# A change to a kernel

A Trainium2 kernel in raw Bass. Each change is traced through the code before it is run; then its result is given, and at the end why.

## The inputs

From the reference program:

~~~python
D_MODEL = 1024
BATCH = 1
SEQ = 256
DEPTH = 1
PLE_DIM = 256
D_CONF = D_MODEL // 2
D_SC = D_MODEL // 2
N_GROUPS_CONF = 8
N_GROUPS_SC = 8
CONF_KERNEL = 31
SC_KERNEL = 3
FFN_KERNEL = 3
D_FF = 2816
EPS = 1e-6
W_IN_COLS = 2 * D_CONF + 3 * D_SC + 2 * D_MODEL
HEAD_DIM = 64
SWA_Q_HEADS = 8
SWA_KV_HEADS = 2
SWA_GROUP = SWA_Q_HEADS // SWA_KV_HEADS
WINDOW = 128
DIFF_HEADS = 4
DIFF_V_DIM = 2 * HEAD_DIM
SWA_WIDTH = SWA_Q_HEADS * HEAD_DIM
DIFF_WIDTH = DIFF_HEADS * DIFF_V_DIM
MIX_WIDTH = SWA_WIDTH + DIFF_WIDTH
QA_COLS = SWA_Q_HEADS * HEAD_DIM
KA_COLS = SWA_KV_HEADS * HEAD_DIM
VA_COLS = SWA_KV_HEADS * HEAD_DIM
QB_COLS = DIFF_HEADS * 2 * HEAD_DIM
KB_COLS = DIFF_HEADS * 2 * HEAD_DIM
VB_COLS = DIFF_HEADS * DIFF_V_DIM
IN_COLS = QA_COLS + KA_COLS + VA_COLS + QB_COLS + KB_COLS + VB_COLS
Q_BLOCK = 128
D_FF_2 = 4 * D_MODEL
CONV_WIDTH = 3
_drawn_inputs = setup_inputs
def setup_inputs(seed=0):
    out = dict(first_inputs(seed))
    for name, value in second_inputs(seed + 1).items():
        if name != "x":
            out[name + "_2"] = value
    return out
def setup_inputs(seed=0):
    import zlib
    import numpy as np
    out = dict(_drawn_inputs(seed))
    spreads = {}
    factors = {'b_gate': 8.0,
     'ln_a_b': 4.768,
     'conv_f_b': 4.076,
     'g_ple': 5.335,
     'diff_lq1_2': 6.161,
     'diff_lk1_2': 5.218,
     'conv_b_2': 3.421,
     'diff_lq2_2': 64.0,
     'diff_lk2_2': 64.0}
    for name, (base, spread) in spreads.items():
        noise = np.random.default_rng([zlib.crc32(name.encode()), seed]).standard_normal(out[name].shape)
        drawn = base * np.exp(spread * noise) if base else spread * noise
        out[name] = __import__('jax').numpy.asarray(drawn.astype(out[name].dtype))
    for name, factor in factors.items():
        out[name] = (out[name] * factor).astype(out[name].dtype)
    return out
~~~

## The kernel

This version passes the check below. Parts that the changes do not touch are left out, as marked.

~~~python
import math
from contextlib import ExitStack
import numpy as np
import concourse.bass as bass
from concourse import mybir
P = 128
TOK = 256
D = 1024
DC = D // P
D_CONF = D_SC = 512
CK = D_CONF // P
TAPS_A, TAPS_B, TAPS_F = 31, 3, 3
# ... lines 13 to 16 left out
HALF = D // 2
HD = 64
# ... lines 19 to 33 left out
RING = 4
# ... lines 35 to 37 left out
RING_PAST = 32
# ... lines 39 to 64 left out
def make_steps():
# ... lines 66 to 68 left out
    for u, tile in enumerate(IN2_TILES):
        at = max(u, 2)
# ... lines 71 to 82 left out
    for i in range(5):
        at = 12 if i == 0 else 13 + 2 * i
# ... lines 85 to 111 left out
IN_DEFERRED = 8
# ... lines 113 to 199 left out
def build(nc, d):
    f32, f32r = mybir.dt.float32, mybir.dt.float32r
    ALU, ACT, AX = mybir.AluOpType, mybir.ActivationFunctionType, mybir.AxisListType
    ds = bass.ds
    with ExitStack() as ctx:
        sem = lambda name: ctx.enter_context(nc.semaphore(name))
        at = [(nc.sbuf_base + 31) // 32 * 32]
        def aligned(offset, size):
            step = 64 if size >= 1024 else 32
            return (offset + step - 1) // step * step
        def sb(name, shape, dt=f32, offset=None, past=0):
            size = 4 * math.prod(shape[1:])
            if offset is not None:
                return nc.alloc_sbuf_tensor_at(name, shape, dt, offset=offset)
            at[0] = aligned(at[0] - past, size) + past
            t = nc.alloc_sbuf_tensor_at(name, shape, dt, offset=at[0])
            at[0] += size
            return t
# ... lines 218 to 227 left out
        inv_ms = sb("inv_ms", [P, 2])
        rstd_in2 = sb("rstd_in2", [P, 2])
        rstd, post_rstd = sb("rstd", [P, 4]), sb("post_rstd", [P, 2])
        minus_half = sb("minus_half", [P, 8])
        o_ss = sb("o_ss", [P, 2, 2])
# ... lines 233 to 241 stand in the diff
        branch_at = aligned(at[0], 4 * DC * TOK)
        branch, o_gain = sb("branch", [P, DC, TOK]), sb("o_gain", [P, 2, D], offset=branch_at)
        h_hi = sb("h_hi", [P, DC, TOK], f32r)
        h_lo = sb("h_lo", [P, DC, TOK], f32r)
        h2_at = at[0]
        h2_hi, h2_lo = sb("h2_hi", [P, DC, TOK], f32r), sb("h2_lo", [P, DC, TOK], f32r)
        side_hi = [sb(f"side_hi{n}", [P, D], f32r, offset=h2_at + 4 * D * n) for n in range(2)]
        side_lo = [sb(f"side_lo{n}", [P, D], f32r, offset=h2_at + 4 * D * (2 + n)) for n in range(2)]
        X_tok = sb("X_tok", [P, 2, D], offset=h2_at)
        branch_tok = sb("branch_tok", [P, 2, D], offset=h2_at + 8 * D)
        src = [sb(f"src{i}", [P, TOK]) for i in range(2)]
        tmp = [sb(f"tmp{i}", [P, TOK]) for i in range(4)]
        sq_at = aligned(at[0], 4 * TOK)
        sq = [sb(f"sq{i}", [P, TOK], offset=sq_at + 4 * TOK * i) for i in range(SQ_RING)]
        at[0] = sq_at + 4 * TOK * SQ_RING
        sq_pair = [sb(f"sq_pair{i}", [P, 2 * TOK], offset=sq_at + 8 * TOK * i) for i in range(SQ_RING // 2)]
# ... lines 258 to 264 left out
        arena = at[0]
        def region(start):
            at_ = [start]
            def place(name, shape, dt=f32):
                size = 4 * math.prod(shape[1:])
                at_[0] = (at_[0] + 63) // 128 * 128 + 64 if dt == f32r else aligned(at_[0], size)
                t = sb(name, shape, dt, offset=at_[0])
# ... lines 272 to 285 left out
        p_raw = place("p_raw", [P, 2, TOK])
        lqk, lprod = place("lqk", [P, 4, HD]), place("lprod", [P, 2, HD])
        p_hi, p_lo = place("p_hi", [P, 2, TOK], f32r), place("p_lo", [P, 2, TOK], f32r)
# ... lines 289 to 303 left out
        bank = [ctx.enter_context(nc.psum_tensor(f"bank{i}", [P, 512], f32)) for i in range(8)]
# ... lines 305 to 314 left out
        def vcol(name, i):
            return vec[:, ds(COL[name] + i, 1)]
# ... lines 317 to 328 left out
        def in_tile(u):
            if u < IN_DEFERRED:
                return a_value[IN_VALUES.index(u)] if u in IN_VALUES else bank[IN_BANKS[u]][:, 0:TOK]
            return bank[slot(u)][:, 0:TOK]
        def s_tile(i):
# ... lines 334 to 341 stand in the diff
            if m < N_SWA:
                return ((0, P + 1), (PIECE, 3 * PIECE - 2))
            return ((0, P), (P, 3 * P))
        def pieces(m):
            step = PIECE if m < N_SWA else P
            return score[:, m % N_SWA, 0:3 * step].rearrange("p (n k) -> p n k", n=3)[:, :, 0:P]
        x_in = [sem(f"x_in{i}") for i in range(4)]
        g_first_in, ident_in, dist_in = sem("g_first_in"), sem("ident_in"), sem("dist_in")
        vec_in, const_in, p_in = sem("vec_in"), sem("const_in"), sem("p_in")
        raw_in = [sem(f"raw_in{i}") for i in range(RING)]
        hi_ready = sem("hi_ready")
# ... lines 353 to 359 stand in the diff
        sq_ready = sem("sq_ready")
        sum_ready = sem("sum_ready")
        pair_sum = sem("pair_sum")
        stat_ready = sem("stat_ready")
        ms_ready = sem("ms_ready")
# ... lines 365 to 419 left out
        def slot(u):
            return u % RING
        def on_side(u):
            return u - UNIT0["out2"] in OUT2_SIDE
        def hi_of(u):
            return side_hi[u - UNIT0["out2"] - OUT2_SIDE[0]] if on_side(u) else w_hi[slot(u)]
        def lo_of(u):
            return side_lo[u - UNIT0["out2"] - OUT2_SIDE[0]] if on_side(u) else w_lo[slot(u)]
# ... lines 428 to 433 left out
        def _(sp):
            def load(name, i, wait, col=0):
                s, n = wait
                if n is not None:
                    sp.wait_ge(lo_ready[s], n)
                sp.dma_start(raw[s][:, col:col + BLOCKS[name] * P],
                             d["w_" + name][ds(i, 1)].rearrange("a p n -> (a p) n")
                             ).then_inc(raw_in[s], 16)
            def load_x(n):
# ... lines 443 to 462 stand in the diff
                         .rearrange("p (c t) -> p c t", c=4)).then_inc(const_in, 16)
# ... lines 464 to 470 stand in the diff
                with sp.Fori(0, full, 1) as it:
                    for j in range(RING):
                        i = first + RING * it + j
                        load(name, i, (slot(base + first + j), it + (base + first + j) // RING),
                             first_col(base + first + j))
                for i in range(first + RING * full, units):
                    load(name, i, (slot(base + i), (base + i) // RING))
                if name == "gate":
                    sp.wait_ge(unit_done, UNIT0["gate"])
                    sp.dma_start(dist[:], d["dist"].rearrange("p (c t) -> p c t", c=2)
                                 ).then_inc(dist_in, 16)
                if name == "up2":
                    sp.wait_ge(h_lo_ready, DEFERRED0["up2"] + DC)
                    sp.wait_ge(sq_ready, SQ["up2", DC - 1])
                    sp.dma_start(post_gain[:], d["post_gain"].partition_broadcast(P)
                                 ).then_inc(post_gain_in, 16)
            for n in range(4):
                b, half = divmod(n, 2)
                sp.wait_ge(out_ready, n + 1)
                sp.dma_start(d["out"][ds(n, 1)].rearrange("a p n -> (a p) n"),
                             X_tok[:, b, o_cols(half)]).then_inc(stored, 16)
            sp.wait_ge(stored, 16 * 4)
        @block.gpsimd
        def _(pool):
            nc.gpsimd.memset(minus_half[:], -0.5).then_inc(pool_const, 1)
            pool.wait_ge(pool_const, 1)
            def rest_of_unit(u, it=0, blocks=None):
                if u < N_UNITS and on_pool(u):
                    s, n = slot(u), (blocks or unit_blocks(u)) * P
                    cols = slice(first_col(u), first_col(u) + n)
                    pool.wait_ge(hi_ready, RING * it + (u + 1))
                    nc.gpsimd.tensor_tensor(w_lo[s][:, cols], raw[s][:, cols],
                                            w_hi[s][:, cols].bitcast(f32), ALU.subtract
                                            ).then_inc(lo_ready[s], 1)
# ... lines 505 to 519 left out
            def fill_pads():
                pool.wait_ge(unit_done, UNIT0["gate"])
# ... lines 522 to 529 left out
            for u in range(1, UNIT0["b_out"] - 1):
                if u + LEAD in (5, 7, 9):
                    pool.wait_ge(lo_ready[slot(u + LEAD - 1)], (u + LEAD - 1) // RING + 1)
                rest_of_unit(u + LEAD)
                if u in (24, 26):
                    c = u // 2 - 12
                    pool.wait_ge(p_hi_ready, c + 1)
                    nc.gpsimd.tensor_tensor(p_lo[:, c, :], p_raw[:, c, :],
                                            p_hi[:, c, :].bitcast(f32), ALU.subtract
# ... lines 539 to 541 left out
            rest_of_unit(UNIT0["b_out"] - 1 + LEAD)
            rest_of_unit(UNIT0["b_out"] + LEAD)
            power("ln")
            for u in range(UNIT0["b_out"] + 1, UNIT0["o"]):
                rest_of_unit(u + LEAD)
            for c in range(DC):
                rest_of_unit(UNIT0["o"] + c + LEAD)
                add_square("up", c)
            for j in range(RING):
                rest_of_unit(UNIT0["up"] + j + LEAD)
# ... lines 552 to 600 left out
            for c in range(DC):
                if c > 0:
                    rest_of_unit(UNIT0["out2"] + c + LEAD)
# ... lines 604 to 612 left out
            for j in range(RING):
                u = UNIT0["up2"] + j + LEAD
                if j == 2:
                    pool.wait_ge(lo_ready[slot(u - 1)], (u - 1) // RING + 1)
                rest_of_unit(u)
                if j == 0:
                    power("up2")
            with pool.Fori(1, FC2 // 2, 1) as it:
                for j in range(RING):
                    rest_of_unit(UNIT0["up2"] + j + LEAD, it, 8)
            for c in range(DC):
                for r in range(4):
                    rest_of_unit(UNIT0["down2"] + 4 * c + r + LEAD)
# ... lines 626 to 630 left out
        def _(act):
            def round_unit(u, it=0, blocks=None):
                s, n = slot(u), (blocks or unit_blocks(u)) * P
                cols = slice(first_col(u), first_col(u) + n)
                act.wait_ge(raw_in[s], 16 * it + 16 * (u // RING + 1))
                if on_side(u):
                    act.wait_ge(unit_done, UNIT0["out2"])
                elif u >= RING:
                    act.wait_ge(unit_done, RING * it + (u - RING + 1))
                nc.scalar.activation(hi_of(u)[:, cols], raw[s][:, cols], ACT.Copy).then_inc(hi_ready, 1)
            def ahead(u):
                if u + LEAD < N_UNITS:
                    round_unit(u + LEAD)
            def square(name, c, source, scale=1.0):
# ... lines 645 to 651 left out
                elif (name, c) not in ADD:
                    if NORM.get(name, 0) > 0:
# ... lines 654 to 661 left out
            def gained(name, c, gain):
                nc.scalar.activation((h2_hi if name in ("in", "in2") else h_hi)[:, c, :],
                                     X[:, c, :], ACT.Copy, scale=gain).then_inc(h_hi_ready, 1)
# ... lines 665 to 668 left out
            def keep_scales(name, parts=1):
                act.wait_ge(rbc_ready, NORM[name] + 1)
                nc.scalar.activation(scales[:, 0:parts, :].rearrange("p s t -> p (s t)"),
                                     rbc_of(name)[:, 0:parts * TOK], ACT.Copy).then_inc(scales_ready, 1)
            def round_chunk(n, hi):
                act.wait_ge(src_ready, n + 1)
                nc.scalar.activation(hi, src[n % 2][:], ACT.Copy).then_inc(op_hi, 1)
            def load_table(function):
                nc.scalar.activation(unused, zeros, function)
            act.dma_start(g_first[:], d["vec"][:, COL["g_mix"]:COL["g_mix"] + DC]
                          ).then_inc(g_first_in, 16)
            act.wait_ge(memset_done, 1)
            load_table(ACT.Sigmoid)
            act.wait_ge(g_first_in, 16)
# ... lines 683 to 698 stand in the diff
                                     ACT.Square).then_inc(sq_ready, 2)
            for u in range(3):
                ahead(u)
            keep_scales("in")
            def gate_sigmoid(i):
                act.wait_ge(scaled, 2 * i + 2)
                nc.scalar.activation(ev[i][:], in_tile(2 * i + 1), ACT.Sigmoid).then_inc(sig_ready, 1)
            def round_in(c):
                round_chunk(CHUNK0["h_in"] + c, h_hi[:, c, :])
# ... lines 708 to 719 left out
            ahead(7)
            round_in(6)
            round_in(7)
            gate_sigmoid(2)
            gate_sigmoid(3)
# ... lines 725 to 735 stand in the diff
                    if r == 0 and i > 0:
                        round_s(i - 1)
                    if r == 0:
                        act.wait_ge(unit_done, u + 1)
                        act.wait_ge(pad_ready, i + 1)
                        nc.scalar.activation(ev[i][:], in_tile(u), ACT.Copy
                                             ).then_inc(sig_ready, 1)
            act.wait_ge(vec_in, 16)
            for n in range(2 * DC):
# ... lines 745 to 752 left out
                act.wait_ge(unit_done, u + 1)
                g, c, b = (gate_b, n, DC + n) if n < DC else (gate_a, n - DC, n - DC)
                nc.scalar.activation(g[:, c, :], in_tile(u), ACT.Sigmoid,
                                     bias=vcol("b_gate", b)).then_inc(gates_ready, 1)
            def keep_embedding(i):
                act.wait_ge(unit_done, UNIT0["ple"] + i + 1)
                nc.scalar.activation(branch[:, 2 * i:2 * i + 2, :].rearrange("p c t -> p (c t)"),
                                     bank[slot(TILE0["ple"] + i)][:], ACT.Copy
# ... lines 761 to 784 left out
            for i in range(4):
# ... lines 786 to 788 left out
                nc.scalar.activation(h2_hi[:, 2 * i:2 * i + 2, :].rearrange("p c t -> p (c t)"),
                                     bank[slot(TILE0["a_out"] + i)][:], ACT.Copy).then_inc(op_hi, 2)
# ... lines 791 to 793 left out
            def round_hidden(n0, j, q):
                act.wait_ge(src_ready, j + (SRC_BEFORE[n0] + 1))
                nc.scalar.activation(f_hi[:, ds(j, 1), :], src[q][:], ACT.Copy).then_inc(op_hi, 1)
# ... lines 797 to 799 left out
            def keep_x(b):
                act.wait_ge(xT_done, b + 1)
                for half in range(2):
                    nc.scalar.activation(X_tok[:, b, o_cols(half)], xT_ps[b][half][:], ACT.Copy
                                         ).then_inc(xT_kept, 1)
            def keep_branch_tok(b, half):
                act.wait_ge(branchT_done, b + 1)
                nc.scalar.activation(branch_tok[:, b, o_cols(half)], branch_ps[b][half][:], ACT.Copy,
                                     scale=post_rstd[:, b:b + 1]).then_inc(branchT_kept, 1)
            def feed_forward(name, it, value_conv, w, b, first=False, last_blocks=None, turn=0):
                base, n0 = UNIT0[name], FF_CHUNK0[name]
                per_pair = 2 if value_conv else 1
                for n in range(RING):
                    q, r = divmod(n, 2)
                    j = 2 * it + q
                    if not (first and n in (1, 2)):
                        round_unit(base + n + LEAD, it, last_blocks if n >= RING - LEAD else 8)
# ... lines 817 to 876 left out
            def copy_v(i):
# ... lines 878 to 880 left out
                nc.scalar.activation(to, bank[slot(IN2_TILE["v_T", i])][:, 0:TOK].rearrange(
                    "p (b n) -> p b n", b=2), ACT.Copy).then_inc(v_ready, 1)
# ... lines 883 to 905 left out
            def round_y(c):
                act.wait_ge(yT_done, (c // 2 * 2 + 2) if c < 4 else c + 1)
                nc.scalar.activation(y_hi[:, c, :], y_tile(c), ACT.Copy, scale=y_gain(c)).then_inc(op_hi, 1)
# ... lines 909 to 915 left out
            def scale_first(m):
                act.wait_ge(den_done, DEN[m])
                for b, (lo, hi) in enumerate(block_cols(m)):
                    nc.scalar.activation(score[:, m % N_SWA, lo:hi], score[:, m % N_SWA, lo:hi],
                                         ACT.Copy, scale=rden[:, m, b:b + 1]).then_inc(first_scaled, 1)
# ... lines 921 to 956 left out
            def keep_branch(name, norm, c, unit, gain):
                act.wait_ge(unit_done, unit + 1)
# ... lines 959 to 981 left out
            def o_squares(half, b):
                if b == 0:
                    act.wait_ge(half_done, half + 1)
                else:
                    act.wait_ge(unit_done, UNIT0["down2"] + 16 * (half + 1))
# ... lines 987 to 990 left out
            for r in range(32):
                ahead(UNIT0["down2"] + r)
# ... lines 993 to 1001 left out
        def _(dve):
            def rest_of_unit(u, it=0, blocks=None):
                if on_pool(u):
                    return
                s, n = slot(u), (blocks or unit_blocks(u)) * P
                cols = slice(first_col(u), first_col(u) + n)
                dve.wait_ge(hi_ready, RING * it + (u + 1))
                nc.vector.tensor_tensor(lo_of(u)[:, cols], raw[s][:, cols],
                                        hi_of(u)[:, cols].bitcast(f32), ALU.subtract
                                        ).then_inc(lo_ready[s], 1)
            def ahead(u):
                if u + LEAD < N_UNITS:
                    rest_of_unit(u + LEAD)
            def gained_rest(name, c, gain):
                hi, lo = (h2_hi, h2_lo) if name in ("in", "in2") else (h_hi, h_lo)
                dve.wait_ge(h_hi_ready, DEFERRED0[name] + c + 1)
                nc.vector.scalar_tensor_tensor(lo[:, c, :], X[:, c, :], gain,
                                               hi[:, c, :].bitcast(f32), ALU.mult, ALU.subtract
# ... lines 1020 to 1044 left out
            def scale_in(u):
                dve.wait_ge(unit_done, u + 1)
                if u == 0:
                    dve.wait_ge(scales_ready, SCALES["in"])
                nc.vector.tensor_tensor(in_tile(u), in_tile(u), scales[:, 0, :], ALU.mult
                                        ).then_inc(scaled, 1)
            def scale_tile(name, n, t, u, it=0, turn=0):
                dve.wait_ge(unit_done, RING * it + (u + 1))
# ... lines 1053 to 1059 left out
            def rest_of_chunk(n, hi, lo):
                dve.wait_ge(op_hi, n + 1)
                nc.vector.tensor_tensor(lo, src[n % 2][:], hi.bitcast(f32), ALU.subtract
                                        ).then_inc(op_lo, 1)
            nc.vector.memset(zeros, 0.0).then_inc(memset_done, 1)
            nc.vector.memset(ones_over[:, 0:P], 1.0 / D_CONF).then_inc(memset_done, 1)
            nc.vector.memset(ones_over[:, P:P + 1], 1.0 / D).then_inc(memset_done, 1)
# ... lines 1067 to 1086 stand in the diff
                    dve.wait_ge(sum_ready, ADD["in", 2 * n - 2])
                both = sumsq[:].rearrange("p s t -> p (s t)")
                nc.vector.tensor_tensor(both, sq_pair[n - 1][:], both, ALU.add).then_inc(sum_ready, 2)
            def conv_steps(first, last):
                for n in range(first, min(last, 2 * TAPS_A)):
# ... lines 1092 to 1113 left out
            def in_sources(first):
                for c in (first, first + 1):
                    n = CHUNK0["h_in"] + c
# ... lines 1117 to 1120 left out
            def in_rests(first):
                for c in (first, first + 1):
                    rest_of_chunk(CHUNK0["h_in"] + c, h_hi[:, c, :], h_lo[:, c, :])
            def pad_a(i):
                dve.wait_ge(sig_ready, i + 1)
                nc.vector.tensor_tensor(a_value[i], in_tile(2 * i), ev[i][:], ALU.mult
# ... lines 1127 to 1142 left out
            dve.wait_ge(src_ready, CHUNK0["h_in"] + DC)
# ... lines 1144 to 1152 left out
            def rest_s(i):
                dve.wait_ge(op_hi, CHUNK0["s"] + i + 1)
                nc.vector.tensor_tensor(s_lo[:, i, :], s_tile(i), s_hi[:, i, :].bitcast(f32),
                                        ALU.subtract).then_inc(op_lo, 1)
            for i in range(CK):
                for r in range(3):
                    u = 8 + 3 * i + r
                    ahead(u)
                    if r == 1:
                        dve.wait_ge(sig_ready, CK + i + 1)
                        dve.wait_ge(unit_done, u + 1)
                        nc.vector.tensor_tensor(cv_pad[:, i, TAPS_B - 1:], in_tile(u),
                                                ev[i][:], ALU.mult).then_inc(pad_ready, 1)
                    if r == 2:
                        dve.wait_ge(sconv_step, 3 * i + 3)
                        dve.wait_ge(unit_done, u + 1)
# ... lines 1169 to 1190 left out
            def gate_branch(i):
                dve.wait_ge(unit_done, UNIT0["b_out"] + i + 1)
# ... lines 1193 to 1198 left out
            for c in range(CK):
                nc.vector.tensor_tensor(conv[:, c, :], conv[:, c, :], rbc[:, 0:TOK],
                                        ALU.subtract).then_inc(ln_step, 1)
# ... lines 1202 to 1257 left out
            def gated(i):
                dve.wait_ge(unit_done, UNIT0["a_out"] + i + 1)
# ... lines 1260 to 1397 left out
            def copy_out(tile, unit):
                kind, i = tile
                source = bank[slot(IN2_TILE[tile])]
                dve.wait_ge(unit_done, UNIT0["in2"] + unit + 1)
# ... lines 1402 to 1583 left out
        def _(pe):
# ... lines 1585 to 1588 left out
            def unit_here(u, it=0):
                pe.wait_ge(lo_ready[slot(u)], it + (u // RING + 1))
            def products(ps, s, block0, ks, hi, lo, start, stop, ready=None, w=None):
                w_of = w or (w_hi[s], w_lo[s])
                for n, k in enumerate(ks):
                    if ready is not None:
                        pe.wait_ge(*ready(k))
                    b = block0 + n
                    wh, wl = (part[:, b * P:(b + 1) * P] for part in w_of)
                    nc.tensor.matmul(ps, wh, hi[:, k, :], start=start and n == 0, stop=False)
                    nc.tensor.matmul(ps, wh, lo[:, k, :], start=False, stop=False)
                    last = nc.tensor.matmul(ps, wl, hi[:, k, :], start=False,
                                            stop=stop and n == len(ks) - 1)
                return last
            def lagging(tiles, ks, hi, lo, hi_here, lo_here, start, stop):
                for k in list(ks) + [None]:
# ... lines 1605 to 1610 left out
                    if k != ks[0]:
                        behind = ks[-1] if k is None else k - 1
                        pe.wait_ge(*lo_here(behind))
                        for ps, s in tiles:
                            last = nc.tensor.matmul(ps, w_hi[s][:, behind * P:(behind + 1) * P],
                                                    lo[:, behind, :], start=False,
                                                    stop=stop and k is None)
                            if stop and k is None:
                                last.then_inc(unit_done, 1)
# ... lines 1620 to 1623 left out
            def chunk_ready(name):
                return lambda k: (op_lo, CHUNK0[name] + k + 1)
            def deferred_ready(name):
                return lambda k: (h_lo_ready, DEFERRED0[name] + k + 1)
            def mean_squares(name):
# ... lines 1629 to 1642 left out
                for n in range(len(parts)):
                    for b in range(2):
                        for k, part in enumerate(sums):
                            if part is last_sq and b == 0:
                                pe.wait_ge(sq_ready, SQ[parts[n], chunks - 1])
                            last = nc.tensor.matmul(stat_of(name)[:, 2 * n + b:2 * n + b + 1],
                                                    part[:, n, b * P:(b + 1) * P], col,
                                                    start=k == 0, stop=k == len(sums) - 1)
                last.then_inc(stat_ready, 1)
            def broadcast_rsqrt(name):
# ... lines 1653 to 1655 left out
                for n, values in enumerate(sources):
                    for b in range(2):
                        last = nc.tensor.transpose(
                            rbc_of(name)[:, (2 * n + b) * P:(2 * n + b + 1) * P],
                            values[:, b:b + 1].broadcast_to([P, P]), ident[:])
                last.then_inc(rbc_ready, 1)
            def plain_units(name, count, hi, lo, ready=None, norm=None, start=0):
                for i in range(start, count):
                    u, t = UNIT0[name] + i, TILE0[name] + i
                    unit_here(u)
                    bank_free(t)
                    products(bank[slot(t)][:, 0:TOK], slot(u), 0, range(DC), hi, lo, True, True,
                             ready if i == 0 else None).then_inc(unit_done, 1)
# ... lines 1669 to 1672 left out
            def first_pair(name, hi, lo, rounded, ready, norm=None, late=2):
                u, t = UNIT0[name], TILE0[name]
                tiles = [(bank[slot(t + n)][:, 0:TOK], slot(u + n)) for n in range(2)]
                for n, (ps, s) in enumerate(tiles):
                    unit_here(u + n)
                    bank_free(t + n)
                    products(ps, s, 0, range(DC - late), hi, lo, True, False,
                             ready if n == 0 else None)
                lagging(tiles, range(DC - late, DC), hi, lo, rounded, ready, False, True)
# ... lines 1682 to 1689 left out
            def rounded_first(u):
                ps = in_tile(u)
                for k in range(DC):
                    wh = w_hi[slot(u)][:, k * P:(k + 1) * P]
                    nc.tensor.matmul(ps, wh, h2_hi[:, k, :], start=k == 0, stop=False)
                    nc.tensor.matmul(ps, wh, h2_lo[:, k, :], start=False, stop=False)
                unit_here(u)
                for k in range(DC):
# ... lines 1698 to 1729 stand in the diff
                        pe.wait_ge(ident_in, 16)
                        broadcast_rsqrt("in")
                products(in_tile(u), slot(u), first, range(first, DC), hi, lo,
                         first == 0, True, ready).then_inc(unit_done, 1)
            with pe.Fori(0, 2, 1) as it:
                for n in range(RING):
                    unit_here(24 + n, it)
                    bank_free(24 + n, it, RING)
                    products(bank[slot(24 + n)][:, 0:TOK], slot(24 + n), 0, range(DC), h_hi, h_lo,
                             True, True).then_inc(unit_done, 1)
            for u in range(IN_STATIC, UNIT0["b_out"]):
                unit_here(u)
                bank_free(u)
                products(bank[slot(u)][:, 0:TOK], slot(u), 0, range(DC), h_hi, h_lo, True, True
                         ).then_inc(unit_done, 1)
                if u == LN_MEAN:
                    for c in range(CK):
                        if c == 0:
                            pe.wait_ge(conv_step, 4 * TAPS_A)
                        last = nc.tensor.matmul(rbc[:, 0:TOK], ones_over[:, 0:P], conv[:, c, :],
                                                start=c == 0, stop=c == CK - 1)
                    last.then_inc(mean_ready, 1)
            def paired_units(name, i, k, hi, lo, ready):
                u, t = UNIT0[name] + i, TILE0[name] + i
                unit_here(u)
                bank_free(t)
                for half in range(2):
                    last = products(bank[slot(t)][:, half * TOK:(half + 1) * TOK], slot(u), half * k,
                                    range(k), hi, lo, True, True,
                                    ready if i == 0 and half == 0 else None)
                last.then_inc(unit_done, 1)
            for i in range(4):
                paired_units("b_out", i, CK, s_hi, s_lo, chunk_ready("s"))
# ... lines 1763 to 1766 left out
            for i in range(4):
                paired_units("ple", i, 2, p_hi, p_lo, lambda k: (p_lo_ready, k + 1))
            for i in range(4):
                paired_units("a_out", i, CK, a_hi, a_lo, chunk_ready("a"))
            first_pair("o", h2_hi, h2_lo, chunk_rounded("mix"), chunk_ready("mix"), late=4)
            plain_units("o", DC, h2_hi, h2_lo, start=2)
            def up_units(it):
                for n in range(RING):
                    u, t = UNIT0["up"] + n, TILE0["up"] + n
                    unit_here(u, it)
                    bank_free(t + RING, it - 1, (4, 2)[n % 2])
                    products(bank[slot(t)][:, 0:TOK], slot(u), 0, range(DC), h_hi, h_lo, True, True
                             ).then_inc(unit_done, 1)
            first_pair("up", h_hi, h_lo, deferred_rounded("up"), deferred_ready("up"), norm="up")
            for n in (2, 3):
                u, t = UNIT0["up"] + n, TILE0["up"] + n
                unit_here(u)
                bank_free(t)
                products(bank[slot(t)][:, 0:TOK], slot(u), 0, range(DC), h_hi, h_lo, True, True
                         ).then_inc(unit_done, 1)
# ... lines 1787 to 1790 left out
            def down_tile(name, i, t, it, per_tile, ready=None):
                k = BLOCKS[name]
                for r in range(per_tile):
                    u = UNIT0[name] + per_tile * i + r
                    unit_here(u, it)
# ... lines 1796 to 1800 left out
                    products(bank[slot(t)][:, 0:TOK], slot(u), 0, range(k * r, k * r + k),
                             f_hi, f_lo, r == 0, r == per_tile - 1, ready).then_inc(unit_done, 1)
            for i in range(DC):
                down_tile("down", i, TILE0["down"] + i, 0, 2, chunk_ready("f") if i == 0 else None)
            plain_units("gate", DC, h_hi, h_lo, deferred_ready("gate"), "gate")
            def project(u):
                t = IN2_TILE[IN2_TILES[u]]
                unit_here(UNIT0["in2"] + u)
# ... lines 1809 to 1815 left out
                products(bank[slot(t)][:, 0:TOK], slot(UNIT0["in2"] + u), first, range(first, DC),
                         h2_hi, h2_lo, first == 0, True).then_inc(unit_done, 1)
            def transpose_v(i):
# ... lines 1819 to 1821 left out
                for b in range(2):
                    last = nc.tensor.transpose(bank[slot(t)][:, b * P:(b + 1) * P],
                                               v_T[i % 2][:, b * P:(b + 1) * P], ident[:])
                last.then_inc(vT_done, 1)
            def score_part(m, b):
# ... lines 1827 to 1833 left out
                cols = slice(0, P) if b == 0 else slice(P, 3 * P)
# ... lines 1835 to 1845 left out
            def transposes(m):
# ... lines 1847 to 1854 left out
                for n in range(3):
                    last = nc.tensor.transpose(probT_ps[:, n * P:(n + 1) * P], source[:, n, :],
                                               ident[:])
                last.then_inc(trans_done, 1)
            def value_product(m):
                kind, h = MAPS[m][:2] if m < N_SWA else ("diff", m - N_SWA)
                width = HD if kind == "swa" else P
                cols = slice(HD * (h // 4), HD * (h // 4) + HD) if kind == "swa" \
# ... lines 1863 to 1876 left out
            def y_transposes(c):
# ... lines 1878 to 1886 left out
                for b in range(2):
                    y = (y_a if c < 4 else y_b)[:, b, (c % 4) * P:(c % 4 + 1) * P]
                    last = nc.tensor.transpose(y_tile(c)[:, b * P:(b + 1) * P], y, ident[:])
                last.then_inc(yT_done, 1)
            def out2_part(i, first, end):
# ... lines 1892 to 1900 left out
                last = products(out2_tile(i), slot(u), first, range(first, end), y_hi, y_lo,
                                first == 0, end == DC, chunk_ready("y"), (hi_of(u), lo_of(u)))
                if end == DC:
                    last.then_inc(unit_done, 1)
# ... lines 1905 to 1934 left out
            def x_transposes(b):
                for c in range(DC):
                    last = nc.tensor.transpose(xT_ps[b][c // 4][:, c % 4 * P:(c % 4 + 1) * P],
                                               X[:, c, b * P:(b + 1) * P], ident[:])
                last.then_inc(xT_done, 1)
            def branch_transposes(b, first, end):
                for c in range(first, end):
                    last = nc.tensor.transpose(branch_ps[b][c // 4][:, c % 4 * P:(c % 4 + 1) * P],
                                               branch[:, c, b * P:(b + 1) * P], ident[:])
                if end == DC:
                    last.then_inc(branchT_done, 1)
# ... lines 1946 to 1963 left out
            for first, end in ((0, DC // 2), (DC // 2, DC)):
                last = products(ff_tile("up2", 3, 0), slot(u + 3), first, range(first, end),
# ... lines 1966 to 1968 left out
            last.then_inc(unit_done, 1)
            def up2_units(it, turn):
                for n in range(RING):
                    u, t = UNIT0["up2"] + n, TILE0["up2"] + n
                    unit_here(u, it)
# ... lines 1974 to 1977 left out
                    products(ff_tile("up2", n, turn), slot(u), 0, range(DC), h_hi, h_lo, True, True
                             ).then_inc(unit_done, 1)
# ... lines 1980 to 1983 left out
            def token_products(half, b, u, j, k, start, stop):
                to, tok = o_tile(half, b)[:], slice(b * P, (b + 1) * P)
                cols = slice(first_col(u) + j * HALF, first_col(u) + (j + 1) * HALF)
                wh, wl = (w[slot(u)][:, cols] for w in (w_hi, w_lo))
# ... lines 1988 to 1990 left out
            for half in range(2):
                for b in range(2):
                    bank_free(TILE0["down2"] - RING + 2 * half + b)
                by_unit = FC2 // 2 if half == 0 else FC2 // 2 - RING
                for r in range(by_unit):
                    u, end = UNIT0["down2"] + 16 * half + r, r == FC2 // 2 - 1
                    unit_here(u)
                    if half == 0:
                        for k in (2 * r, 2 * r + 1):
                            pe.wait_ge(*chunk_ready("f2")(k))
                    for b in range(2):
                        for j in range(2):
                            last = token_products(half, b, u, j, 2 * r + j,
                                                  r == 0 and j == 0, end and j == 1)
                        if b == 0 and end:
                            last.then_inc(half_done, 1)
                    last.then_inc(unit_done, 1)
            for b in range(2):
                for r in range(FC2 // 2 - RING, FC2 // 2):
                    u = UNIT0["down2"] + 16 + r
                    if b == 0:
                        unit_here(u)
                    for j in range(2):
                        last = token_products(1, b, u, j, 2 * r + j, False,
                                              r == FC2 // 2 - 1 and j == 1)
                    if b == 1:
                        last.then_inc(unit_done, 1)
                if b == 0:
                    last.then_inc(half_done, 1)
def units_of(w, k_blocks, order=None):
    K, N = w.shape
    t = w.reshape(K // P, P, N // P, P).transpose(2, 0, 1, 3)
    if order is not None:
        t = t[order]
    t = t.reshape(-1, k_blocks, P, P).transpose(0, 2, 1, 3)
    return t.reshape(-1, P, k_blocks * P)
def kernel(**inputs):
# ... lines 2028 to 2030 left out
    def columns(v):
        v = v.reshape(-1, v.shape[-1])
        return v.reshape(v.shape[0], -1, P).transpose(2, 1, 0).reshape(P, -1)
    def feature_major(x):
        return x.reshape(TOK, -1, P).transpose(2, 1, 0).reshape(P, -1)
# ... lines 2036 to 2041 left out
    q_a = w2[:, 0:512].reshape(D, 2, 4, HD).transpose(0, 2, 1, 3).reshape(D, 512)
# ... lines 2043 to 2046 left out
    weights = {
        "in": units_of(a["w_in"][0], 8, in_order),
        "b_out": units_of(a["w_b_out"][0], 8), "ple": units_of(a["w_ple"][0], 4),
        "a_out": units_of(a["w_a_out"][0], 8), "o": units_of(a["w_o"][0], 8),
        "up": units_of(a["w_up"][0], 8, up_order), "down": units_of(a["w_down"][0], 11),
        "gate": units_of(a["w_ple_gate"][0], 8), "in2": w_in2,
        "out2": units_of(a["w_out_2"][0], 8), "up2": units_of(a["w_up_2"][0], 8, up2_order),
# ... lines 2054 to 2059 stand in the diff
        vectors[name] = v.reshape(-1, 2 * FC2, P)[:, up2_order].reshape(-1, 2 * D_FF2)
    q, k = np.arange(P)[:, None], np.arange(P)[None, :]
    diag = np.where(q >= k, q - k, MASKED)
    swa = np.concatenate([diag, np.where(q < k, P + q - k, MASKED), diag], axis=1)
    diff = np.concatenate([diag, P + q - k, diag], axis=1)
    arrays = {f"w_{name}": w for name, w in weights.items()}
    arrays["x"] = feature_major(a["x"][0]).reshape(P, 4, 2 * TOK).transpose(1, 0, 2)
# ... lines 2067 to 2081 left out
    out = r.results[0]["out"].reshape(2, 2, P, HALF).transpose(0, 2, 1, 3)
    return np.ascontiguousarray(out).reshape(1, TOK, D)
~~~

## The check

Each version is built for the chip and then run in the instruction-level simulator with its race detector on. The run must end, and the outputs must be finite and agree with the reference within bounds. A version can fail by a data race, a semaphore race, a deadlock, NaN or inf, wrong values, a read of memory that it has not written, or a refusal by the build. The simulator fills memory that was never written with NaN and refuses most reads of bytes that still belong to an earlier tile.

## Change 1, to the kernel above

~~~diff
--- before.py
+++ after.py
@@ -233,9 +233,13 @@
         o_ms, o_rstd = sb("o_ms", [P, 2]), sb("o_rstd", [P, 2])
         zeros, unused = ones_over[:, P + 1:P + 2], ones_over[:, P + 2:P + 3]
         UNIT_MAX = max(b for _, _, b in PHASES) * P
+        ring_at = aligned(at[0] - RING_PAST, 4 * UNIT_MAX) + RING_PAST
         raw = [sb(f"raw{i}", [P, UNIT_MAX], past=RING_PAST) for i in range(RING)]
         w_hi = [sb(f"w_hi{i}", [P, UNIT_MAX], f32r, past=RING_PAST) for i in range(RING)]
         w_lo = [sb(f"w_lo{i}", [P, UNIT_MAX], f32r, past=RING_PAST) for i in range(RING)]
+        first_raw, first_w_hi, first_w_lo = (
+            sb(f"first_{name}", [P, 2, UNIT_MAX], dt, offset=ring_at + RING * n * 4 * UNIT_MAX)
+            for n, (name, dt) in enumerate((("raw", f32), ("w_hi", f32r), ("w_lo", f32r))))
         x_at = aligned(at[0], 4 * DC * TOK)
         X, post_gain = sb("X", [P, DC, TOK]), sb("post_gain", [P, D], offset=x_at)
         o_sq = sb("o_sq", [P, HALF], offset=x_at + 4 * D)
@@ -334,8 +338,8 @@
             return in_tile(10 + 3 * i)
         def o_tile(half, b):
             return bank[UP2_BANKS[2 * half + b]]
-        def first_half(half):
-            return slice(half * DC // 2 * P, (half + 1) * DC // 2 * P)
+        def piece(tile, i):
+            return tile[:, :, 2 * i * P:2 * (i + 1) * P]
         def o_cols(half):
             return slice(HALF * half, HALF * half + HALF)
         def block_cols(m):
@@ -353,7 +357,8 @@
         lo_ready = [sem(f"lo_ready{i}") for i in range(RING)]
         unit_done = sem("unit_done")
         src_ready = sem("src_ready")
-        first_in, first_hi, first_lo = sem("first_in"), sem("first_hi"), sem("first_lo")
+        first_in = [sem(f"first_in{i}") for i in range(2)]
+        first_hi, first_lo = sem("first_hi"), sem("first_lo")
         op_hi, op_lo = sem("op_hi"), sem("op_lo")
         p_hi_ready, p_lo_ready = sem("p_hi_ready"), sem("p_lo_ready")
         sq_src = sem("sq_src")
@@ -443,20 +448,18 @@
                 sp.dma_start(X[:, 2 * n:2 * n + 2, :],
                              d["x"][ds(n, 1)].rearrange("a p (c t) -> (a p) c t", c=2)
                              ).then_inc(x_in[n], 16)
-            def load_first(half, done):
-                sp.dma_start(raw[0][:, first_half(half)],
-                             d["w_in"][ds(0, 1)].rearrange("a p n -> (a p) n")[:, first_half(half)]
+            def load_first(i, done):
+                sp.dma_start(piece(first_raw, i),
+                             d["w_first"][ds(i, 1)].rearrange("a p (u n) -> (a p) u n", u=2)
                              ).then_inc(done, 16)
-            load_x(0)
-            load_first(0, first_in)
-            load_x(1)
-            load_first(1, raw_in[0])
-            load_x(2)
-            load_x(3)
-            load("in", 1, (1, None))
+            for i in range(4):
+                load_x(i)
+                load_first(i, first_in[i] if i < 2 else raw_in[i - 2])
             load("in", 2, (2, None))
             sp.dma_start(ident[:], d["ident"]).then_inc(ident_in, 16)
             load("in", 3, (3, None))
+            for i in range(RING, 2 * RING):
+                load("in", i, (slot(i), 1))
             sp.dma_start(vec[:], d["vec"]).then_inc(vec_in, 16)
             sp.dma_start(p_raw[:], d["p"].rearrange("p (c t) -> p c t", c=2)).then_inc(p_in, 16)
             sp.dma_start(lqk[:], d["lqk"].partition_broadcast(P)
@@ -464,7 +467,7 @@
             sp.dma_start(sinks[:], d["sinks"].partition_broadcast(P)).then_inc(const_in, 16)
             for name, units, _ in PHASES:
                 base = UNIT0[name]
-                first = RING if name in ("in", "down2") else 0
+                first = {"in": 2 * RING, "down2": RING}.get(name, 0)
                 for i in range(first if name == "down2" else 0):
                     load(name, i, (slot(base + i), (base + i) // RING), first_col(base + i))
                 full = (units - first) // RING
@@ -683,16 +686,12 @@
             for c in range(DC):
                 act.wait_ge(x_in[c // 2], 16)
                 gained("in", c, g_first[:, c:c + 1])
-                if c == 1:
-                    act.wait_ge(first_in, 16)
-                    nc.scalar.activation(w_hi[0][:, first_half(0)], raw[0][:, first_half(0)], ACT.Copy
-                                         ).then_inc(first_hi, 1)
-                if c == 3:
-                    act.wait_ge(raw_in[0], 16)
-                    nc.scalar.activation(w_hi[0][:, first_half(1)], raw[0][:, first_half(1)], ACT.Copy
-                                         ).then_inc(hi_ready, 1)
-            for u in (1, 2):
-                round_unit(u)
+                if c % 2 == 1:
+                    i = c // 2
+                    act.wait_ge(first_in[i] if i < 2 else raw_in[i - 2], 16)
+                    nc.scalar.activation(piece(first_w_hi, i), piece(first_raw, i), ACT.Copy
+                                         ).then_inc(first_hi if i < 2 else hi_ready, 1)
+            round_unit(2)
             for n in range(DC // 2):
                 to = sumsq[:].rearrange("p s t -> p (s t)") if n == 0 else sq_pair[n - 1][:]
                 nc.scalar.activation(to, X[:, 2 * n:2 * n + 2, :].rearrange("p c t -> p (c t)"),
@@ -725,11 +724,12 @@
             def round_s(i):
                 act.wait_ge(src_ready, CHUNK0["s"] + i + 1)
                 nc.scalar.activation(s_hi[:, i, :], s_tile(i), ACT.Copy).then_inc(op_hi, 1)
-            act.wait_ge(p_in, 16)
-            for c in range(2):
-                nc.scalar.activation(p_hi[:, c, :], p_raw[:, c, :], ACT.Copy
-                                     ).then_inc(p_hi_ready, 1)
             for i in range(CK):
+                if i == 2:
+                    act.wait_ge(p_in, 16)
+                    for c in range(2):
+                        nc.scalar.activation(p_hi[:, c, :], p_raw[:, c, :], ACT.Copy
+                                             ).then_inc(p_hi_ready, 1)
                 for r in range(3):
                     u = 8 + 3 * i + r
                     ahead(u)
@@ -1067,20 +1067,24 @@
             for i in (0, 1):
                 nc.vector.memset(a_pad[i][:, 0:TAPS_A - 1], 0.0).then_inc(memset_done, 1)
             nc.vector.memset(cv_pad[:, :, 0:TAPS_B - 1], 0.0).then_inc(memset_done, 1)
-            def rest_of_first(half, here, done):
-                dve.wait_ge(*here)
-                nc.vector.tensor_tensor(w_lo[0][:, first_half(half)], raw[0][:, first_half(half)],
-                                        w_hi[0][:, first_half(half)].bitcast(f32), ALU.subtract
-                                        ).then_inc(done, 1)
+            def rest_of_first(i):
+                dve.wait_ge(first_hi if i < 2 else hi_ready, i % 2 + 1)
+                if i < 3:
+                    nc.vector.tensor_tensor(piece(first_w_lo, i), piece(first_raw, i),
+                                            piece(first_w_hi, i).bitcast(f32), ALU.subtract
+                                            ).then_inc(first_lo, 1)
+                    return
+                cols = slice(6 * P, DC * P)
+                for u in range(2):
+                    nc.vector.tensor_tensor(w_lo[u][:, cols], raw[u][:, cols],
+                                            w_hi[u][:, cols].bitcast(f32), ALU.subtract
+                                            ).then_inc(lo_ready[u], 1)
             dve.wait_ge(g_first_in, 16)
             for c in range(DC):
                 gained_rest("in", c, g_first[:, c:c + 1])
-                if c == 1:
-                    rest_of_first(0, (first_hi, 1), first_lo)
-                if c == 3:
-                    rest_of_first(1, (hi_ready, 1), lo_ready[0])
-            for u in (1, 2):
-                rest_of_unit(u)
+                if c % 2 == 1:
+                    rest_of_first(c // 2)
+            rest_of_unit(2)
             for n in range(1, DC // 2):
                 dve.wait_ge(sq_ready, 2 * n + 2)
                 if n > 1:
@@ -1698,32 +1702,33 @@
                     last = nc.tensor.matmul(ps, w_lo[slot(u)][:, k * P:(k + 1) * P], h2_hi[:, k, :],
                                             start=False, stop=k == DC - 1)
                 last.then_inc(unit_done, 1)
-            for u in range(24):
-                if u > 1:
-                    unit_here(u)
+            for i in range(4):
+                if i < 3:
+                    pe.wait_ge(first_lo, i + 1)
+                for u in range(2):
+                    if i == 3:
+                        unit_here(u)
+                    last = products(in_tile(u), u, 2 * i, (2 * i, 2 * i + 1), h2_hi, h2_lo,
+                                    i == 0, i == 3, deferred_ready("in"))
+                    if i == 3:
+                        last.then_inc(unit_done, 1)
+            pe.wait_ge(hi_ready, 3)
+            rounded_first(2)
+            for u in range(3, 24):
+                unit_here(u)
                 if u in IN_FREE:
                     name, n = IN_FREE[u]
                     pe.wait_ge(sems[name], n)
                 elif u >= 12:
                     bank_free(u)
                 early = u < IN_DEFERRED
-                ready = deferred_ready("in") if u == 0 else \
-                    chunk_ready("h_in") if u == IN_DEFERRED else None
+                ready = chunk_ready("h_in") if u == IN_DEFERRED else None
                 hi, lo = (h2_hi, h2_lo) if early else (h_hi, h_lo)
                 first = 0
-                if u == 0:
-                    first = DC // 2
-                    pe.wait_ge(first_lo, 1)
-                    products(in_tile(0), 0, 0, range(first), hi, lo, True, False, ready)
-                    unit_here(0)
-                if u == 1:
-                    pe.wait_ge(hi_ready, u + 1)
-                    rounded_first(u)
-                    continue
-                if u in (2, 3):
-                    first = DC - 2 if u == 2 else DC // 2
+                if u in (3, 4):
+                    first = 2
                     products(in_tile(u), slot(u), 0, range(first), hi, lo, True, False)
-                    if u == 2:
+                    if u == 3:
                         pe.wait_ge(memset_done, 3)
                         mean_squares("in")
                     else:
@@ -2054,6 +2059,7 @@
         "down2": a["w_down_2"][0].reshape(FC2 // 2, 2, P, 2, HALF).transpose(3, 0, 2, 1, 4)
                  .reshape(FC2, P, D),
     }
+    weights["first"] = weights["in"][:2].reshape(2, P, 4, 2 * P).transpose(2, 1, 0, 3).reshape(4, P, 4 * P)
     vectors = {name: a[name] for name, _ in VEC_COLS}
     for name in ("conv_w_2", "conv_b_2"):
         v = vectors[name]
~~~

### Trace

1. The hunks, in order.
 - Layout: `ring_at`, and `first_raw/first_w_hi/first_w_lo` `[P, 2, UNIT_MAX]` laid over slots 0 and 1 of the three rings.
 - `first_half` becomes `piece`, 256 columns of both units.
 - `first_in` becomes two semaphores.
 - SP: four x pieces alternate with four weight pieces; units 4 to 7 are loaded before `vec`, `p_raw`, `lqk`, `sinks`; the "in" loop starts at 8.
 - ACT: four piece roundings, then `round_unit(2)`; the p rounding moves to i == 2.
 - DVE: `rest_of_first` per piece, then `rest_of_unit(2)`.
 - PE: units 0 and 1 interleave over four pieces, unit 2 uses `rounded_first`, units 3 and 4 carry the norm work.
 - Host: `weights["first"]`.

2. Do the overlays land on the ring slots? The printed layouts use up to 11 blocks ("down"), so `UNIT_MAX` is 1408 and a slot is 5632 bytes, which is 88 * 64. `sb` with `past=32` aligns `at - 32` to 64 and adds 32; after raw0 the cursor less 32 is still a multiple of 64, so raw1 starts exactly 5632 bytes later. `ring_at` repeats that formula with the same step. The offset `RING * n * 4 * UNIT_MAX` is 22528 n bytes, the start of `w_hi[0]` at n = 1 and `w_lo[0]` at n = 2. `[:, u, cols]` is therefore slot u. An 8-block group would also be a multiple of 64. No space is added.

3. Is the host piece in the order that the DMA expects? `weights["in"][:2]` is (2, 128, 1024); the reshape gives (u, p, piece, 256) and `transpose(2, 1, 0, 3)` gives (piece, p, u, n). The DMA reads `a p (u n) -> (a p) u n` with u = 2, n = 256. Piece 3 holds columns 768 to 1023, equal to `slice(6 * P, DC * P)`. The name becomes `w_first` through `arrays`. Both DMA sides keep partitions in dim 0.

4. Semaphore counts for the pieces. Pieces 0 and 1 add 16 to `first_in[0]` and `first_in[1]`; pieces 2 and 3 add 16 to `raw_in[0]` and `raw_in[1]`. ACT waits 16 on each, at c = 1, 3, 5, 7. `first_hi` goes to 2, `hi_ready` to 2, and unit 2 makes it 3, as `rest_of_unit(2)` needs. DVE waits `first_hi` 1, 2, then `hi_ready` 1, 2 from `i % 2 + 1`. `first_lo` reaches 3; piece 3 raises `lo_ready[0]` and `lo_ready[1]` to 1 each. Every wait has one possible meaning. Each in-flight DMA has its own semaphore, which is what the Trainium skill's DMA page asks.

5. Can load 4 or 5 overwrite bytes still being read? `load("in", 4, (0, 1))` waits `lo_ready[0]` >= 1, raised by the last DVE read of raw[0]. Pieces 0 to 2 were read by earlier DVE instructions; the Trainium skill's TensorE page calls the DVE queue strict FIFO, and those are pure reads of raw ahead of the signalling one. ACT's reads precede the DVE waits on `first_hi` and `hi_ready`. Load 5 has the same chain on slot 1. Then `raw_in[0]` and `raw_in[1]` reach 32, the value `round_unit(4)` and `round_unit(5)` wait for.

6. SP loop. "in" has 4608 / 128 = 36 units. With first = 8, full = 7; it = 0, j = 0 loads unit 8 with wait 2; it = 3 loads 20 with wait 5; it = 6, j = 3 loads 35 with wait 6 + 2 = 8. The tail is empty. Units 4 to 7 are loaded once.

7. Can the later `vec`, `p_raw` and constants starve something that frees SP? SP stops at most for `lo_ready[3]` >= 1. That needs unit 3 rounded by ACT in `ahead(0)`, right after the squares, and only `memset_done` 1, `g_first_in`, x and weights stand before it. ACT's `vec_in` wait is far later. DVE's lines between its sums and `ahead` are partly left out; the printed ones need no `vec`.

8. The p rounding. At i = 2 ACT has passed round 16 and comes to u = 14. The pool wants `p_hi_ready` only at u = 24 and 26, after its own `rest_of_unit(27)`. Nothing ACT needs for u = 11 to 14 rests on those waits. `p_in` is met once SP passes load 7. This closes.

9. PE pieces. For i = 0 PE waits `first_lo` 1, then for u = 0, 1 uses blocks 0, 1 and `h_lo_ready` for k = 0, 1. For i = 2 it waits 3. At i = 3 `unit_here(0)` and `unit_here(1)` wait for 1. Start is set only at i == 0 and n == 0, stop only at i == 3. `unit_done` becomes 1, then 2. ACT's `round_unit(4)` writes w_hi[0] at `unit_done` 1, after every matmul of unit 0, while unit 1 uses only slot 1.

10. Do the two open groups clear each other's bits? The Trainium skill's PSUM page says `first_mm` clears the whole 2 KiB bank on the quadrants. `in_tile(0)` and `in_tile(1)` are given by `IN_VALUES`, `a_value` and `IN_BANKS`, left out. `pad_a` writes `a_value[i]` from `in_tile(2 * i)`, which fits unit 0 having a value tile and unit 1 a gate bank. Nothing printed puts 0 and 1 in one bank; this stays a residual risk.

11. Unit 2: PE waits `hi_ready` 3, then `rounded_first(2)` does the w_hi products, `unit_here(2)`, then w_lo, giving `unit_done` 3. Start is k == 0 only. The h2 chunks were waited for in step 9.

12. Norm work now sits inside unit 3 (mean squares) and unit 4 (broadcast). Can it deadlock? Mean squares stands behind `unit_here(3)`, whose rest needs `hi_ready` 4 and no statistic on ACT. The broadcast stands behind `unit_here(4)`: ACT rounds 3, 4, 5 before `keep_scales("in")`; `round_unit(4)` needs load 4 and `unit_done` 1, `round_unit(5)` `unit_done` 2, both met. The order of DVE's `ahead(0)`, `ahead(1)` against its statistic copy and `scale_in(0)` is left out; no printed line puts the scale first. The statistic and broadcast banks against tiles 3 and 4 are left out too.

13. After first = 2 in units 3 and 4, `products` resumes with block0 = 2, ks 2 to 7, start False. Unit 8 keeps its `chunk_ready("h_in")`. The new operands are ACT and DVE reads and writes of SBUF with equal shapes, and f32r outputs feed matmuls as before.

14. Weighing: addresses, data order and counts all agree, and each overwrite has its wait. The riskiest new access is the two interleaved accumulation groups of units 0 and 1, closed as far as printed by separate tiles and single starts; next comes the later norm work, closed on ACT by rounding ahead of `keep_scales`. The forecast is a pass, with doubt kept for the left-out bank table and DVE order.

Verdict before the run: it passes the check (chance of passing: 77 in 100).

### Result

The version read memory that it had not written, or went out of bounds.

~~~text
RuntimeError: Attempt to read data for sbuf tensor w_hi0_72 (id: 29) accessed memory that's potentially conflicting with
  - first_w_hi_81 (line 213, 
~~~

## Trying a fix

The message, cut after "line 213", refuses a read through `w_hi0` of bytes that belong to `first_w_hi`. ACT writes the four roundings of units 0 and 1 through `piece(first_w_hi, i)`. PE's `products(in_tile(u), u, ...)` passes no `w`, so it reads `w_hi[0]` from piece 0 on. Equal addresses do not help: the overlay's writes make it the owner. The added `first_*` tensors together with that call set this off. The same slip stands in `w_lo` for pieces 0 to 2, and in piece 3 of `rest_of_first`, which reads `raw[u]` and `w_hi[u]`. A repair must write and read each byte of both units through one name until unit 4 or 5 rewrites it. Handing the overlay views to `products` and using them in piece 3 does so and keeps each two-unit DMA and rounding.

~~~diff
--- before.py
+++ after.py
@@ -1077,6 +1077,6 @@
                 cols = slice(6 * P, DC * P)
                 for u in range(2):
-                    nc.vector.tensor_tensor(w_lo[u][:, cols], raw[u][:, cols],
-                                            w_hi[u][:, cols].bitcast(f32), ALU.subtract
+                    nc.vector.tensor_tensor(first_w_lo[:, u, cols], first_raw[:, u, cols],
+                                            first_w_hi[:, u, cols].bitcast(f32), ALU.subtract
                                             ).then_inc(lo_ready[u], 1)
             dve.wait_ge(g_first_in, 16)
@@ -1710,5 +1710,6 @@
                         unit_here(u)
                     last = products(in_tile(u), u, 2 * i, (2 * i, 2 * i + 1), h2_hi, h2_lo,
-                                    i == 0, i == 3, deferred_ready("in"))
+                                    i == 0, i == 3, deferred_ready("in"),
+                                    (first_w_hi[:, u, :], first_w_lo[:, u, :]))
                     if i == 3:
                         last.then_inc(unit_done, 1)
~~~

Units 0 and 1 are now loaded, rounded, subtracted and multiplied through the overlays alone; units 4 and 5 write the slots by their own names before those are read. Addresses, counts and waits stay. Unit 4 may retake slot 0 while unit 1 is still read through the same overlay, which is sound if ownership goes by bytes. The left-out bank table and DVE order could still hide a second fault, so a pass is likely but not certain. Chance of passing: 77 in 100.

The patched version passed the check.

The run bears out the cause: with each read made under the name that last wrote the bytes, the check passes. The patch changes only the names under which the same bytes are written and read, so the program does the same work as before and only the check is quiet; it was not run on a chip. It adds no wait and gives up neither an overlap nor a part of the change. The hunks on `rest_of_first` and on PE's `products` were run only together, and the printed part of the message does not name the instruction that read `w_hi0`; both of them did. Another place to mend is the layout, with each ring allocated as one tensor and its slots taken as views.

## Why change 1 failed

The rule comes from the check's statement and the message: in most reads, bytes last written through one tensor may not be read through another tensor laid over them, until they are written again under the reader's name. Order and equal addresses do not lift it. Before the change `w_hi[0][:, first_half(0)]` was written and read as `w_hi[0]`, and unit 1 likewise as `w_hi[1]`, so each byte had one name.

On a chip. Only the checker objects to this; by the code and the pages no harm to the result on a chip follows (not run).

The trace in hindsight. Step 2 recounted that `first_w_hi` begins at `w_hi[0]` and took equal addresses as enough. Step 9 then followed PE through blocks 0 and 1 without asking under which name they had been written. Step 13 said that the f32r outputs "feed matmuls as before", though the writer's name was new and the reader's was not. The default `w_of = w or (w_hi[s], w_lo[s])` shows the mismatch in printed code.

Step 14's "addresses, data order and counts all agree" left ownership out and named the interleaved accumulation groups as the riskiest new access. The patched version keeps those groups, their order and the norm work of units 3 and 4, and it passes, so the doubts of steps 10 and 12 hid no second fault that the check reports.

To carry over. When a change lays a new tensor over existing ones, pair every read with the name that last wrote those bytes. This simulator can refuse a read across names even when addresses and semaphores are right.
